# A change to a kernel

A Trainium2 kernel in Tile for eight cores. Each change is traced through the code before it is run; then its result is given, and at the end why.

## The inputs

From the reference program:

~~~python
D_MODEL = 1024
BATCH = 1
SEQ = 1024
DEPTH = 1
ATT_HEADS = 8
ATT_KV_HEADS = 2
ATT_HEAD_DIM = 64
ATT_WIDTH = ATT_HEADS * ATT_HEAD_DIM
WINDOW = 128
ATT_BLOCK = 128
N_BUCKETS = 32
MAX_DISTANCE = 128
ML_HEADS = 4
ML_DQK = 64
ML_DV = 128
ML_WIDTH = ML_HEADS * ML_DV
ML_CHUNK = 64
CONV_K = 4
D_MIX = ATT_WIDTH + ML_WIDTH
IN_SPLITS = [ATT_WIDTH, ATT_KV_HEADS * ATT_HEAD_DIM, ATT_KV_HEADS * ATT_HEAD_DIM,
             ML_HEADS * ML_DQK, ML_HEADS * ML_DQK, ML_WIDTH, ML_WIDTH, ML_HEADS, ML_HEADS]
N_IN = sum(IN_SPLITS)
SPLIT_POINTS = [int(v) for v in np.cumsum(IN_SPLITS)[:-1]]
N_GROUPS = 4
EXPERTS_PER_GROUP = 4
N_EXPERTS = N_GROUPS * EXPERTS_PER_GROUP
TOP_K = 2
D_FF_EXPERT = 512
EPS = 1e-6
kernel_name = "hymba_swa_mlstm_hier_moe"
_drawn_inputs = setup_float32
def setup_float32(seed: int = 0) -> dict:
    key = jax.random.key(0)
    ks = jax.random.split(key, 20)
    f32 = jnp.float32
    nrm = lambda k, shape, s: jax.random.normal(k, shape, f32) * s
    gate_b = jnp.concatenate([
        nrm(ks[9], (DEPTH, ML_HEADS), 0.1),
        jnp.linspace(3.0, 6.0, ML_HEADS, dtype=f32)[None, :] + nrm(ks[10], (DEPTH, ML_HEADS), 0.1)], axis=-1)
    return {
        "x": nrm(ks[0], (BATCH, SEQ, D_MODEL), 1.0),
        "rel_bias": nrm(ks[1], (N_BUCKETS, ATT_HEADS), 0.5),
        "norm_mix_g": 1.0 + nrm(ks[2], (DEPTH, D_MODEL), 0.02),
        "w_in": nrm(ks[3], (DEPTH, D_MODEL, N_IN), D_MODEL ** -0.5),
        "q_norm_g": 1.0 + nrm(ks[4], (DEPTH, ATT_HEAD_DIM), 0.02),
        "k_norm_g": 1.0 + nrm(ks[5], (DEPTH, ATT_HEAD_DIM), 0.02),
        "attn_sink": nrm(ks[6], (DEPTH, ATT_HEADS), 0.5),
        "conv_w": nrm(ks[7], (DEPTH, CONV_K, 2 * ML_HEADS * ML_DQK), CONV_K ** -0.5),
        "conv_b": nrm(ks[8], (DEPTH, 2 * ML_HEADS * ML_DQK), 0.02),
        "gate_b": gate_b,
        "mlstm_norm_g": 1.0 + nrm(ks[11], (DEPTH, ML_WIDTH), 0.02),
        "w_out": nrm(ks[12], (DEPTH, D_MIX, D_MODEL), D_MIX ** -0.5),
        "norm_ffn_g": 1.0 + nrm(ks[13], (DEPTH, D_MODEL), 0.02),
        "w_router_group": nrm(ks[14], (DEPTH, D_MODEL, N_GROUPS), D_MODEL ** -0.5),
        "b_router_group": nrm(ks[15], (DEPTH, N_GROUPS), 0.01),
        "w_router_expert": nrm(ks[16], (DEPTH, D_MODEL, N_EXPERTS), D_MODEL ** -0.5),
        "b_router_expert": nrm(ks[17], (DEPTH, N_EXPERTS), 0.01),
        "w_gate": nrm(ks[18], (DEPTH, N_EXPERTS, D_MODEL, D_FF_EXPERT), D_MODEL ** -0.5),
        "w_up": nrm(jax.random.fold_in(ks[18], 1), (DEPTH, N_EXPERTS, D_MODEL, D_FF_EXPERT), D_MODEL ** -0.5),
        "w_down": nrm(ks[19], (DEPTH, N_EXPERTS, D_FF_EXPERT, D_MODEL), D_FF_EXPERT ** -0.5),
    }
def setup_float32(seed=0):
    import zlib
    import numpy as np
    out = dict(_drawn_inputs(seed))
    spreads = {}
    factors = {'q_norm_g': 6.43,
     'k_norm_g': 6.996,
     'attn_sink': 64.0,
     'conv_b': 2.866,
     'mlstm_norm_g': 10.103,
     'b_router_group': 62.3,
     'b_router_expert': 14.593,
     'norm_ffn_g': 3.235}
    for name, (base, spread) in spreads.items():
        noise = np.random.default_rng([zlib.crc32(name.encode()), seed]).standard_normal(out[name].shape)
        drawn = base * np.exp(spread * noise) if base else spread * noise
        out[name] = __import__('jax').numpy.asarray(drawn.astype(out[name].dtype))
    for name, factor in factors.items():
        out[name] = (out[name] * factor).astype(out[name].dtype)
    return out
def setup_inputs():
    return {k: jnp.asarray(v).astype(jnp.bfloat16) for k, v in setup_float32(0).items()}
~~~

## The kernel

This version passes the check below. Parts that the changes do not touch are left out, as marked.

~~~python
import math
from contextlib import ExitStack
import ml_dtypes
import numpy as np
import concourse.bass as bass
from concourse import mybir
ACT = mybir.ActivationFunctionType
ALU = mybir.AluOpType
AX = mybir.AxisListType
BF = mybir.dt.bfloat16
F32 = mybir.dt.float32
I32 = mybir.dt.int32
U32 = mybir.dt.uint32
GROUPS = [list(range(8))]
NEG = -1.0e30
EPS = 1e-6
CAP = 256
def input_shard_spec():
    ex = (None, ("core_a", "core_b", "hbm"), None, None)
    return {"w_gate": ex, "w_up": ex, "w_down": ex}
def _consts():
    p = np.arange(128)
    big = np.concatenate([np.eye(128), np.eye(128)[::-1], (p[:, None] < p[None, :]).astype(np.float64)], 1)
    small = np.zeros((4, 768), np.float32)
    for h in range(4):
        small[h, h * 128:h * 128 + 128] = -1.0
    for i in range(2):
        small[2 * i, 512 + i * 128:512 + i * 128 + 64] = 1.0
        small[2 * i + 1, 512 + i * 128 + 64:512 + i * 128 + 128] = 1.0
    return big.astype(ml_dtypes.bfloat16), small
def _bucket_onehot():
    n = np.arange(384)
    dist = 255 - n
# ... lines 34 to 45 left out
def kernel(tc, ins, outs):
    nc = tc.nc
    out = outs[0]
    V, A, P, S, T = nc.vector, nc.scalar, nc.gpsimd, nc.sync, nc.tensor
# ... lines 50 to 55 left out
    for c in range(8):
        pc[c, :, :8] = (np.arange(8) < c).astype(np.float32)[None]
        pc[c, :, 8] = 1.0 if c > 0 else 0.0
        pc[c, :, 9] = 0.0 if c > 0 else NEG
    pctab = nc.inline_tensor(pc, name="pctab")
    gr_d = nc.dram_tensor("gr_d", [8, 384], BF)
    t_all = nc.dram_tensor("t_all", [1024, 1024], BF)
    zbuf = nc.dram_tensor("zbuf", [1152, 1024], BF)
    with (
        tc.sbuf_pool(name="cst", bufs=1) as cp,
        tc.sbuf_pool(name="wts", bufs=1) as wp,
        tc.sbuf_pool(name="per", bufs=1) as gp,
        tc.psum_pool(name="psb", bufs=1) as pb,
    ):
        stk = ExitStack()
        sp = stk.enter_context(tc.sbuf_pool(name="ph1", bufs=1))
        pid = S.partition_id()
        W = wp.tile([128, 8, 2312], BF, name="W")
        win = ins["w_in"][0].rearrange("(k p) n -> p k n", p=128)
        def ldw(a, b):
            return S.dma_start(out=W[:, :, a:b], in_=win[:, :, a:b])
        xr = gp.tile([128, 2, 1024], BF, name="xr")
        S.dma_start(out=xr[:, 1, :], in_=ins["x"][0, bass.ds(pid * 128, 128), :])
        cst = cp.tile([128, 384], BF, name="cst")
        A.dma_start(out=cst[:], in_=ctab[:, :])
        prm = cp.tile([32, 128], BF, name="prm")
        V.memset(prm[:], 0.0)
        A.dma_start(out=prm[0:8, :], in_=ins["norm_mix_g"][0, :].rearrange("(k p) -> k p", p=128))
        P.dma_start(out=prm[8:24, :], in_=ins["conv_w"][0].rearrange("j (m p) -> (j m) p", p=128))
        P.dma_start(out=prm[24:28, :], in_=ins["conv_b"][0, :].rearrange("(m p) -> m p", p=128))
# ... lines 86 to 88 left out
        rb = cp.tile([32, 8], BF, name="rb")
        A.dma_start(out=rb[:], in_=ins["rel_bias"][:, :])
        ohs = cp.tile([32, 768], BF, name="ohs")
        A.dma_start(out=ohs[:], in_=ohtab[:, :])
        ldw(2304, 2312)
        ldw(768, 1024)
        S.dma_start(out=xr[:, 0, :], in_=ins["x"][0, bass.ds(((pid + 7) % 8) * 128, 128), :])
        pcs = cp.tile([128, 12], F32, name="pcs")
        S.dma_start(out=pcs[:], in_=pctab[bass.ds(pid, 1), :, :].rearrange("o p f -> (o p) f"))
# ... lines 98 to 102 left out
        gb_i = cp.tile([4, 1], BF, name="gb_i")
        gb_f = cp.tile([4, 1], BF, name="gb_f")
        P.dma_start(out=gb_i[:], in_=ins["gate_b"][0, 0:4].rearrange("(h o) -> h o", o=1))
        P.dma_start(out=gb_f[:], in_=ins["gate_b"][0, 4:8].rearrange("(h o) -> h o", o=1))
        sml = cp.tile([4, 768], F32, name="sml")
        P.dma_start(out=sml[:], in_=stab[:, :])
        sink = cp.tile([128, 8], BF, name="sink")
        P.dma_start(out=sink[:], in_=ins["attn_sink"][0:1, :].to_broadcast([128, 8]))
        mg = cp.tile([128, 512], BF, name="mg")
        P.dma_start(out=mg[:], in_=ins["mlstm_norm_g"][0:1, :].to_broadcast([128, 512]))
        fg = cp.tile([128, 1024], BF, name="fg")
        P.dma_start(out=fg[:], in_=ins["norm_ffn_g"][0:1, :].to_broadcast([128, 1024]))
        rbias = cp.tile([128, 20], BF, name="rbias")
        P.dma_start(out=rbias[:, 0:4], in_=ins["b_router_group"][0:1, :].to_broadcast([128, 4]))
        P.dma_start(out=rbias[:, 4:20], in_=ins["b_router_expert"][0:1, :].to_broadcast([128, 16]))
        wr = cp.tile([128, 8, 20], BF, name="wr")
        P.dma_start(out=wr[:, :, 0:4], in_=ins["w_router_group"][0].rearrange("(k p) n -> p k n", p=128))
        P.dma_start(out=wr[:, :, 4:20], in_=ins["w_router_expert"][0].rearrange("(k p) n -> p k n", p=128))
        idb = cst[:, 0:128]
        flip = cst[:, 128:256]
        idft = cp.tile([128, 128], F32, name="idft")
        V.tensor_copy(idft[:], idb)
        idf = idft[:]
        ones = cp.tile([128, 128], F32, name="ones")
        V.memset(ones[:], 1.0)
        onb = cp.tile([128, 128], BF, name="onb")
        V.memset(onb[:], 1.0)
        e064 = cp.tile([128, 256], F32, name="e064")
# ... lines 131 to 133 left out
        mh = cp.tile([128, 12], F32, name="mh")
        V.memset(mh[:], -0.5)
        mskT = cp.tile([128, 128], BF, name="mskT")
        zero = cp.tile([128, 128], BF, name="zero")
        V.memset(zero[:], 0.0)
        P.affine_select(out=mskT[:], in_=zero[:], pattern=[[1, 128]], compare_op=ALU.is_ge, fill=NEG, base=0, channel_multiplier=-1)
        psn = [0]
        def ps(shape, dt=F32, tag="a", bufs=2):
            psn[0] += 1
            return pb.tile(shape, dt, name=f"ps{psn[0]}", tag=tag, bufs=bufs)
        pp_ = ps([128, 32], BF, tag="a")
        T.transpose(pp_[:], prm[:], idb[0:32, 0:32])
        par = cp.tile([128, 32], F32, name="par")
        V.tensor_copy(par[:], pp_[:])
        gg = cp.tile([128, 1], F32, name="gg")
# ... lines 149 to 151 left out
        grs = cp.tile([8, 384], BF, name="grs")
        V.tensor_tensor(grs[:], grp[:], ohs[0:8, 384:768], op=ALU.add)
        A.dma_start(out=gr_d[:, :], in_=grs[:])
        bias = cp.tile([128, 8, 256], BF, name="bias")
        S.dma_start(out=bias[:], in_=bass.AP(tensor=gr_d, offset=0, ap=[[1, 128], [384, 8], [1, 256]]))
        V.tensor_scalar(bias[:, :, 0:128], bias[:, :, 0:128], pcs[:, 9:10], None, op0=ALU.add)
        WO = wp.tile([128, 8, 1024], BF, name="WO")
        wo = ins["w_out"][0].rearrange("(k p) n -> p k n", p=128)
        S.dma_start(out=WO[:, 0:4, :], in_=wo[:, 0:4, :])
        S.dma_start(out=WO[:, 4:8, :], in_=wo[:, 4:8, :])
        ssx = sp.tile([128, 2], F32, name="ssx")
        rx = sp.tile([128, 2], F32, name="rx")
        junk = gp.tile([128, 1024], F32, name="junk")
        for b in (1, 0):
            A.activation(junk[:], xr[:, b, :], ACT.Square, accum_out=ssx[:, b:b + 1])
        def rsqrt(dst, src, scale):
            V.tensor_scalar(dst, src, scale, EPS, op0=ALU.mult, op1=ALU.add)
            P.tensor_tensor(dst, dst, mh[:, 0:src.shape[1]], op=ALU.pow)
        rsqrt(rx[:], ssx[:], 1.0 / 1024)
        hi = sp.tile([128, 8, 256], BF, name="hi")
        lo = sp.tile([128, 8, 256], BF, name="lo")
        for b in (1, 0):
            for kk in range(2):
# ... lines 175 to 179 left out
                xg = sp.tile([128, 4, 128], F32, name="xg", bufs=2)
# ... lines 181 to 183 left out
        dg = sp.tile([128, 256], F32, name="dg")
# ... lines 185 to 188 left out
        rbc = sp.tile([128, 256], F32, name="rbc")
        V.tensor_copy(rbc[:], prb[:])
        def projT(pst, c0, m, toks):
            n = 0
            for k in range(8):
                for h in (hi, lo):
                    T.matmul(pst, lhsT=W[:, k, c0:c0 + m], rhs=h[:, k, toks], start=(n == 0), stop=(n == 15))
                    n += 1
        def projR(pst, c0, w, b):
            n = 0
            for k in range(8):
                for h in (hi, lo):
                    T.matmul(pst, lhsT=h[:, k, b * 128:b * 128 + 128], rhs=W[:, k, c0:c0 + w], start=(n == 0), stop=(n == 15))
                    n += 1
# ... lines 203 to 207 left out
        gt = sp.tile([128, 128], F32, name="gt")
        V.memset(gt[:], 0.0)
        ip = sp.tile([4, 128], F32, name="ip")
        fp = sp.tile([4, 128], F32, name="fp")
# ... lines 212 to 215 left out
        af = sp.tile([4, 128], F32, name="af")
# ... lines 217 to 219 left out
        lf = sp.tile([4, 128], F32, name="lf")
        V.scalar_tensor_tensor(lf[:], fp[:], 0.0, af[:], op0=ALU.min, op1=ALU.subtract)
        Fl = sp.tile([4, 128], F32, name="Fl")
        cm = sp.tile([4, 128], F32, name="cm")
# ... lines 224 to 231 left out
        gT = sp.tile([128, 128], F32, name="gT")
        V.tensor_copy(gT[:], pgt[:])
        mloc = sp.tile([128, 4], F32, name="mloc")
        V.tensor_tensor(mloc[:], gT[:, 32:36], gT[:, 64:68], op=ALU.add)
        wsx = sp.tile([128, 4], F32, name="wsx")
# ... lines 237 to 243 left out
        DT = sp.tile([128, 512], F32, name="DT")
# ... lines 245 to 247 left out
        qk = sp.tile([128, 4, 131], F32, name="qk")
        cv = sp.tile([128, 4, 128], F32, name="cv")
        en = sp.tile([128, 4, 128], F32, name="en")
        qkT = sp.tile([128, 4, 128], F32, name="qkT")
# ... lines 252 to 270 left out
        vm = sp.tile([128, 4, 129], F32, name="vm")
        V.memset(vm[:, :, 128:129], 1.0)
        A.activation(vm[:, :, 0:128], pv[:].rearrange("p (h v) -> p h v", h=4), ACT.Copy, scale=rx[:, 1:2])
        kw = sp.tile([128, 4, 64], F32, name="kw")
# ... lines 275 to 279 left out
        ux = sp.tile([128, 2, 132], F32, name="ux")
        V.memset(ux[:, :, 131:132], 0.0)
        agr = sp.tile([4, 2], F32, name="agr")
# ... lines 283 to 293 left out
        uall = sp.tile([128, 8, 264], F32, name="uall")
        with tc.collective(replica_groups=GROUPS, shared_outs=[uall[:]], sems=1) as cc:
            (rs,) = cc.sems
            inc = st_send = cc.remote_dma_broadcast_einops(uall[:], ux[:].rearrange("p a b -> p (a b)"), remote_sem=rs, repeat="R p f -> S p R f")
            cc.wait_inc(rs, inc, acquire=[uall[:]])
        def after(inst, dep):
            tc.add_manual_dep(inst.ins, dep.ins.name, mybir.DependencyInfo(mybir.DependencyClass.Sync, mybir.DependencyReason.DATA), reason="pace")
        WG, WU, WD = [], [], []
        for e in range(2):
            g = wp.tile([128, 8, 512], BF, name=f"wg{e}")
            u = wp.tile([128, 8, 512], BF, name=f"wu{e}")
            d = wp.tile([128, 4, 1024], BF, name=f"wd{e}")
            for t_, n_ in ((g, "w_gate"), (u, "w_up"), (d, "w_down")):
                i_ = S.dma_start(out=t_[:], in_=ins[n_][0, e].rearrange("(k p) n -> p k n", p=128))
                if e == 0 and n_ == "w_gate":
                    after(i_, cc.last_trigger)
            WG.append(g), WU.append(u), WD.append(d)
        zt = cp.tile([128, 2048], BF, name="zt")
        V.memset(zt[:], 0.0)
        zv = zbuf[0:1024, :].rearrange("(a p two) d -> a p (two d)", p=128, two=2)
        for i in range(4):
            S.dma_start(out=zv[i], in_=zt[:])
        pst = ps([128, 512], tag="a")
        pst2 = ps([128, 512], tag="a")
        for h in range(4):
            i, q0 = h // 2, (h % 2) * 64
            dst = pst if q0 == 0 else pst2
            T.matmul(dst[:, i * 128:i * 128 + 128], lhsT=qkT[q0:q0 + 64, 2 + i, :], rhs=qkT[q0:q0 + 64, i, :], start=True, stop=True)
        SD = sp.tile([128, 4, 128], F32, name="SD")
        for par_, src in ((0, pst), (1, pst2)):
            V.scalar_tensor_tensor(SD[:, par_::2, :], src[:, 0:256].rearrange("p (i t) -> p i t", i=2), 1.0 / 32, DT[:].rearrange("p (h t) -> p h t", h=4)[:, par_::2, :], op0=ALU.mult, op1=ALU.mult)
        ini = sp.tile([128, 4, 129], F32, name="ini")
        for i in range(2):
            pi_ = ps([128, 2, 129], tag="a")
            for h2 in range(2):
                h = 2 * i + h2
                T.matmul(pi_[:, h2, :], lhsT=SD[:, h, :], rhs=vm[:, h, :], start=True, stop=True)
            A.activation(ini[:, 2 * i:2 * i + 2, :], pi_[:], ACT.Copy)
        qkr = sp.tile([128, 12, 64], F32, name="qkr")
        vhi = sp.tile([128, 2, 128], BF, name="vhi")
        vlo = sp.tile([128, 2, 128], BF, name="vlo")
# ... lines 335 to 343 left out
        sq = sp.tile([128, 12, 64], F32, name="sq")
        V.tensor_tensor(sq[:], qkr[:], qkr[:], op=ALU.mult)
        ssq = sp.tile([128, 12], F32, name="ssq")
# ... lines 347 to 349 left out
        qT = sp.tile([128, 4, 128], F32, name="qT")
        kT = sp.tile([128, 256], F32, name="kT")
# ... lines 352 to 360 left out
        mx = sp.tile([128, 8], F32, name="mx")
# ... lines 362 to 369 left out
        nm = sp.tile([128, 8], F32, name="nm")
        V.tensor_scalar(nm[:], mx[:], -1.0, None, op0=ALU.mult)
        es = sp.tile([128, 8], F32, name="es")
        V.tensor_tensor(es[:], sink[:], mx[:], op=ALU.subtract)
        A.activation(es[:], es[:], ACT.Exp)
        sm = sp.tile([128, 8], F32, name="sm")
        Pm = sp.tile([128, 8, 256], BF, name="Pm")
# ... lines 377 to 380 left out
        mix = gp.tile([128, 1024], F32, name="mix")
        PT = sp.tile([128, 16, 128], BF, name="PT")
# ... lines 383 to 399 left out
        hrx = sp.tile([128, 1], F32, name="hrx")
        V.tensor_scalar(hrx[:], rx[:, 1:2], 0.5, None, op0=ALU.mult)
        og = sp.tile([128, 512], F32, name="og")
# ... lines 403 to 406 left out
        gm = sp.tile([128, 2, 8], F32, name="gm")
        V.tensor_tensor(gm[:], ua[:, :, :, 130], pcs[:, 0:8].unsqueeze(1).to_broadcast([128, 2, 8]), op=ALU.mult)
        pf = sp.tile([128, 2, 8], F32, name="pf")
        for i in range(2):
            V.tensor_tensor_scan(pf[:, i, :], ones[:, 0:8], gm[:, i, :], 0.0, op0=ALU.mult, op1=ALU.add)
        tot = sp.tile([128, 2], F32, name="tot")
        V.tensor_copy(tot[:], pf[:, :, 7])
        val = sp.tile([128, 2, 8], F32, name="val")
        nmsk = sp.tile([128, 8], F32, name="nmsk")
# ... lines 416 to 420 left out
        mi = sp.tile([128, 2], F32, name="mi")
# ... lines 422 to 425 left out
        ci = sp.tile([128, 2, 129], F32, name="ci")
# ... lines 427 to 433 left out
        mfl = sp.tile([128, 4], F32, name="mfl")
        V.tensor_tensor(mfl[:].rearrange("p (i two) -> p two i", two=2), pmi[:].rearrange("p (two i) -> p two i", two=2), gT[:, 32:36].rearrange("p (i two) -> p two i", two=2), op=ALU.add)
        mr = sp.tile([128, 4], F32, name="mr")
        V.tensor_tensor(mr[:], mfl[:], mloc[:], op=ALU.max)
        ex = sp.tile([128, 12], F32, name="ex")
# ... lines 439 to 442 left out
        nu = sp.tile([128, 4, 129], F32, name="nu")
# ... lines 444 to 449 left out
        den = sp.tile([128, 4], F32, name="den")
# ... lines 451 to 455 left out
        ssh = sp.tile([128, 4], F32, name="ssh")
# ... lines 457 to 462 left out
        stk = ExitStack()
        sp = stk.enter_context(tc.sbuf_pool(name="ph2", bufs=1, reuse_waits="tile"))
        kp = stk.enter_context(tc.sbuf_pool(name="wrk", bufs=2, reuse_waits="tile"))
        def split_T(src, name):
            h_ = sp.tile([128, 1024], BF, name=name + "h")
            l_ = sp.tile([128, 1024], BF, name=name + "l")
            hT = sp.tile([128, 8, 128], BF, name=name + "hT")
            lT = sp.tile([128, 8, 128], BF, name=name + "lT")
            for half in range(2):
                sl = slice(half * 512, half * 512 + 512)
                A.activation(h_[:, sl], src[:, sl], ACT.Copy)
                V.tensor_tensor(l_[:, sl], src[:, sl], h_[:, sl], op=ALU.subtract)
                for a, aT in ((h_, hT), (l_, lT)):
                    pt = ps([128, 4, 128], BF, tag="a")
                    for k in range(4):
                        c0 = half * 512 + k * 128
                        T.transpose(pt[:, k, :], a[:, c0:c0 + 128], idb)
                    if a is h_:
                        A.activation(aT[:, half * 4:half * 4 + 4, :], pt[:], ACT.Copy)
                    else:
                        V.tensor_copy(aT[:, half * 4:half * 4 + 4, :], pt[:])
            return h_, hT, lT
        _, mhT, mlT = split_T(mix, "mx_")
        x1 = gp.tile([128, 1024], F32, name="x1")
        px1 = [ps([128, 512], tag="s", bufs=4) for _ in range(2)]
        for kh in range(2):
            for nh in range(2):
                for k in range(kh * 4, kh * 4 + 4):
                    for m_ in (mhT, mlT):
                        T.matmul(px1[nh][:], lhsT=m_[:, k, :], rhs=WO[:, k, nh * 512:nh * 512 + 512], start=(k == 0 and m_ is mhT), stop=(k == 7 and m_ is mlT))
        for nh in range(2):
            V.tensor_tensor(x1[:, nh * 512:nh * 512 + 512], px1[nh][:], xr[:, 1, nh * 512:nh * 512 + 512], op=ALU.add)
        ss2 = sp.tile([128, 1], F32, name="ss2")
        A.activation(junk[:], x1[:], ACT.Square, accum_out=ss2[:])
        rsqrt(ss2[:], ss2[:], 1.0 / 1024)
        tt = sp.tile([128, 1024], F32, name="tt")
        V.scalar_tensor_tensor(tt[:], x1[:], ss2[:], fg[:], op0=ALU.mult, op1=ALU.mult)
        th, thT, tlT = split_T(tt, "t_")
        plg = ps([128, 20], tag="a")
        n = 0
        for k in range(8):
            for m_ in (thT, tlT):
                T.matmul(plg[:], lhsT=m_[:, k, :], rhs=wr[:, k, :], start=(n == 0), stop=(n == 15))
                n += 1
        lg = sp.tile([128, 20], F32, name="lg")
        V.tensor_tensor(lg[:], plg[:], rbias[:], op=ALU.add)
        gmx = sp.tile([128, 1], F32, name="gmx")
        V.reduce_max(gmx[:], lg[:, 0:4], axis=AX.X)
        ngm = sp.tile([128, 1], F32, name="ngm")
        V.tensor_scalar(ngm[:], gmx[:], -1.0, None, op0=ALU.mult)
        ge = sp.tile([128, 4], F32, name="ge")
        gs = sp.tile([128, 1], F32, name="gs")
        A.activation(ge[:], lg[:, 0:4], ACT.Exp, bias=ngm[:], accum_out=gs[:])
        goh = sp.tile([128, 4], F32, name="goh")
        V.tensor_scalar(goh[:], lg[:, 0:4], gmx[:], None, op0=ALU.is_ge)
        V.tensor_scalar(goh[:], goh[:], -1.0, -NEG, op0=ALU.add, op1=ALU.mult)
        em = sp.tile([128, 4, 4], F32, name="em")
        V.tensor_tensor(em[:], lg[:, 4:20].rearrange("p (g e) -> p g e", g=4), goh[:].unsqueeze(2).to_broadcast([128, 4, 4]), op=ALU.add)
        top = sp.tile([128, 8], F32, name="top")
        emf = em[:].rearrange("p g e -> p (g e)")
        V.max(top[:], emf)
        w12 = sp.tile([128, 2], F32, name="w12")
        dl = sp.tile([128, 1], F32, name="dl")
        V.tensor_tensor(dl[:], top[:, 1:2], top[:, 0:1], op=ALU.subtract)
        A.activation(dl[:], dl[:], ACT.Exp)
        V.scalar_tensor_tensor(w12[:, 0:1], dl[:], 1.0, gs[:], op0=ALU.add, op1=ALU.mult)
        V.reciprocal(w12[:, 0:1], w12[:, 0:1])
        V.tensor_tensor(w12[:, 1:2], w12[:, 0:1], dl[:], op=ALU.mult)
        comb = sp.tile([128, 16], F32, name="comb")
        c2 = sp.tile([128, 16], F32, name="c2")
        V.tensor_scalar(comb[:], emf, top[:, 0:1], w12[:, 0:1], op0=ALU.is_equal, op1=ALU.mult)
        V.tensor_scalar(c2[:], emf, top[:, 1:2], w12[:, 1:2], op0=ALU.is_equal, op1=ALU.mult)
        V.tensor_tensor(comb[:], comb[:], c2[:], op=ALU.add)
        call = sp.tile([128, 8, 16], F32, name="call")
        with tc.collective(replica_groups=GROUPS, shared_outs=[t_all[:, :], call[:]], sems=2) as cc:
            r0, r1 = cc.sems
            i0 = cc.remote_dma_broadcast_einops(t_all[:, :], th[:], remote_sem=r0, repeat="R p f -> S (R p) f")
            i1 = cc.remote_dma_broadcast_einops(call[:], comb[:], remote_sem=r1, repeat="R p f -> S p R f")
            cc.wait_inc(r0, i0, acquire=[t_all[:, :]])
            cc.wait_inc(r1, i1, acquire=[call[:]])
        io = sp.tile([128, 128], F32, name="io")
        P.iota(io[:], [[1, 128]], base=0, channel_multiplier=0, allow_small_or_imprecise_dtypes=True)
        tokid = sp.tile([128, 8], F32, name="tokid")
        P.iota(tokid[:], [[128, 8]], base=0, channel_multiplier=1, allow_small_or_imprecise_dtypes=True)
        j128 = sp.tile([128, 8], F32, name="j128")
        P.iota(j128[:], [[128, 8]], base=0, channel_multiplier=0, allow_small_or_imprecise_dtypes=True)
        padc = sp.tile([128, 1], F32, name="padc")
        P.iota(padc[:], [[1, 1]], base=1024, channel_multiplier=1, allow_small_or_imprecise_dtypes=True)
        pidv = V.partition_id()
        my = sp.tile([128, 2, 8], F32, name="my")
        V.tensor_copy(my[:].rearrange("p e s -> p s e"), call[:, :, bass.ds(pidv * 2, 2)])
        mk = sp.tile([128, 2, 8], BF, name="mk")
        V.tensor_scalar(mk[:], my[:], 0.0, None, op0=ALU.is_gt)
        cmk = sp.tile([128, 2, 8], BF, name="cmk")
        for e in range(2):
            V.tensor_tensor_scan(cmk[:, e, :], onb[:, 0:8], mk[:, e, :], 0.0, op0=ALU.mult, op1=ALU.add)
        cex = sp.tile([128, 2, 8], BF, name="cex")
        V.tensor_tensor(cex[:], cmk[:], mk[:], op=ALU.subtract)
        ppos = ps([128, 16], tag="a")
        T.matmul(ppos[:], lhsT=cst[:, 256:384], rhs=mk[:].rearrange("p e s -> p (e s)"), start=True, stop=False)
        T.matmul(ppos[:], lhsT=onb[:], rhs=cex[:].rearrange("p e s -> p (e s)"), start=False, stop=True)
        pcn = ps([128, 16], tag="a")
        T.matmul(pcn[:], lhsT=onb[:], rhs=cmk[:].rearrange("p e s -> p (e s)"), start=True, stop=True)
        cnt = sp.tile([128, 2], F32, name="cnt")
        V.tensor_copy(cnt[:], pcn[:].rearrange("p (e s) -> p e s", e=2)[:, :, 7])
        cmx = sp.tile([128, 1], F32, name="cmx")
        V.reduce_max(cmx[:], cnt[:], axis=AX.X)
        cmi = sp.tile([128, 1], I32, name="cmi")
        V.tensor_copy(cmi[:], cmx[:])
        pos = sp.tile([128, 16], F32, name="pos")
        V.scalar_tensor_tensor(pos[:], mk[:].rearrange("p e s -> p (e s)"), -4096.0, ppos[:], op0=ALU.mult, op1=ALU.add)
        V.tensor_scalar(pos[:], pos[:], 4096.0, None, op0=ALU.add)
        gej = sp.tile([128, 16, 8], F32, name="gej")
        V.tensor_tensor(gej[:], pos[:].unsqueeze(2).to_broadcast([128, 16, 8]), j128[:].unsqueeze(1).to_broadcast([128, 16, 8]), op=ALU.is_ge)
        tl = sp.tile([128, 16], F32, name="tl")
        V.reduce_sum(tl[:], gej[:], axis=AX.X)
        pm = sp.tile([128, 16], F32, name="pm")
        V.tensor_scalar(tl[:], tl[:], -1.0, -128.0, op0=ALU.add, op1=ALU.mult)
        V.tensor_tensor(pm[:], pos[:], tl[:], op=ALU.add)
        thj = sp.tile([128, 16, 8], F32, name="thj")
        V.tensor_tensor(thj[:, :, 0:7], gej[:, :, 0:7], gej[:, :, 1:8], op=ALU.subtract)
        V.tensor_copy(thj[:, :, 7:8], gej[:, :, 7:8])
        tv = sp.tile([128, 16, 3], F32, name="tv")
        V.tensor_copy(tv[:, 0:8, 0], tokid[:])
        V.tensor_copy(tv[:, 8:16, 0], tokid[:])
        V.tensor_copy(tv[:, :, 1], my[:].rearrange("p e s -> p (e s)"))
        V.memset(tv[:, :, 2:3], 1.0)
        vals = sp.tile([128, 16, 3, 8], F32, name="vals")
        for q in range(3):
            V.tensor_tensor(vals[:, :, q, :], thj[:], tv[:, :, q].unsqueeze(2).to_broadcast([128, 16, 8]), op=ALU.mult)
        ohm = sp.tile([128, 16, 128], F32, name="ohm")
        V.tensor_tensor(ohm[:], io[:].unsqueeze(1).to_broadcast([128, 16, 128]), pm[:].unsqueeze(2).to_broadcast([128, 16, 128]), op=ALU.is_equal)
        sidx = sp.tile([128, 2, 8], I32, name="sidx")
        gidx = sp.tile([128, 2, 8], I32, name="gidx")
        wsl = sp.tile([128, 2, 8], F32, name="wsl")
        for e in range(2):
            psl = ps([128, 24], tag="a")
            for s in range(8):
                T.matmul(psl[:], lhsT=ohm[:, e * 8 + s, :], rhs=vals[:, e * 8 + s, :, :].rearrange("p a b -> p (a b)"), start=(s == 0), stop=(s == 7))
            em1 = sp.tile([128, 8], F32, name=f"em1_{e}")
            V.tensor_scalar(em1[:], psl[:, 16:24], -1.0, padc[:], op0=ALU.add, op1=ALU.mult)
            fi = sp.tile([128, 8], F32, name=f"fi_{e}")
            V.tensor_tensor(fi[:], psl[:, 0:8], em1[:], op=ALU.subtract)
            V.tensor_copy(sidx[:, e, :], fi[:])
            V.tensor_copy(gidx[:, e, :], psl[:, 0:8])
            V.tensor_copy(wsl[:, e, :], psl[:, 8:16])
        def expert(e, j0):
            tg = kp.tile([128, 2, 1024], BF, name="tg")
            tT = kp.tile([128, 8, 256], BF, name="tT")
            for jj in range(2):
                P.indirect_dma_start(out=tg[:, jj, :], out_offset=None, in_=t_all[:, :], in_offset=bass.IndirectOffsetOnAxis(ap=gidx[:, e, j0 + jj:j0 + jj + 1].bitcast(U32), axis=0))
                for kk in range(2):
                    pt = ps([128, 4, 128], BF, tag="a")
                    for k in range(4):
                        c0 = (kk * 4 + k) * 128
                        T.transpose(pt[:, k, :], tg[:, jj, c0:c0 + 128], idb)
                    dst = tT[:, kk * 4:kk * 4 + 4, jj * 128:jj * 128 + 128]
                    if kk == 0:
                        A.activation(dst, pt[:], ACT.Copy)
                    else:
                        V.tensor_copy(dst, pt[:])
            hh = kp.tile([128, 4, 256], BF, name="hh")
            for f in range(4):
                pg = ps([128, 512], tag="s", bufs=4)
                for q, w in ((0, WG[e]), (1, WU[e])):
                    for k in range(8):
                        T.matmul(pg[:, q * 256:q * 256 + 256], lhsT=w[:, k, f * 128:f * 128 + 128], rhs=tT[:, k, :], start=(k == 0), stop=(k == 7))
                sg = kp.tile([128, 256], F32, name="sg")
                A.activation(sg[:], pg[:, 0:256], ACT.Silu)
                V.tensor_tensor(hh[:, f, :], sg[:], pg[:, 256:512], op=ALU.mult)
            for jj in range(2):
                yt = kp.tile([128, 1024], BF, name="yt")
                for nh in range(2):
                    py = ps([128, 512], tag="s", bufs=4)
                    for f in range(4):
                        T.matmul(py[:], lhsT=hh[:, f, jj * 128:jj * 128 + 128], rhs=WD[e][:, f, nh * 512:nh * 512 + 512], start=(f == 0), stop=(f == 3))
                    if nh == 0:
                        A.activation(yt[:, 0:512], py[:], ACT.Copy, scale=wsl[:, e, j0 + jj:j0 + jj + 1])
                    else:
                        V.tensor_scalar(yt[:, 512:1024], py[:], wsl[:, e, j0 + jj:j0 + jj + 1], None, op0=ALU.mult)
                P.indirect_dma_start(
                    out=zbuf[:, :], out_offset=bass.IndirectOffsetOnAxis(ap=sidx[:, e, j0 + jj:j0 + jj + 1].bitcast(U32), axis=0),
                    in_=yt[:], in_offset=None, compute_op=ALU.add)
        for e in range(2):
            expert(e, 0)
        nmax = nc.values_load(cmi[0:1, 0:1], min_val=0, max_val=1024)
        for j0 in (2, 4, 6):
            with tc.If(nmax > j0 * 128):
                for e in range(2):
                    expert(e, j0)
        yall = W[:, :, 0:1024]
        with tc.collective(replica_groups=GROUPS, shared_outs=[yall], sems=1) as cc:
            (rs,) = cc.sems
            inc = cc.remote_dma_broadcast_einops(yall, zbuf[0:1024, :], remote_sem=rs, rearrange="R (S t) d -> S t R d")
            cc.wait_inc(rs, inc, acquire=[yall])
        fin = sp.tile([128, 1024], BF, name="fin")
        for nh in range(2):
            sl = slice(nh * 512, nh * 512 + 512)
            pf_ = ps([128, 512], tag="s", bufs=4)
            for r in range(8):
                T.matmul(pf_[:], lhsT=idb, rhs=yall[:, r, sl], start=(r == 0), stop=(r == 7))
            V.tensor_tensor(fin[:, sl], pf_[:], x1[:, sl], op=ALU.add)
        fall = W[:, :, 1024:2048]
        with tc.collective(replica_groups=GROUPS, shared_outs=[fall], sems=1) as cc:
            (rs,) = cc.sems
            inc = cc.remote_dma_broadcast_einops(fall, fin[:], remote_sem=rs, repeat="R p f -> S p R f")
            cc.wait_inc(rs, inc, acquire=[fall])
        S.dma_start(out=out[0].rearrange("(r p) d -> p r d", p=128), in_=fall)
        stk.close()
~~~

## The check

Each version is built for the chip and then run in the instruction-level simulator with its race detector on. The run must end, and the outputs must be finite and agree with the reference within bounds. A version can fail by a data race, a semaphore race, a deadlock, NaN or inf, wrong values, a read of memory that it has not written, or a refusal by the build. The simulator fills memory that was never written with NaN and refuses most reads of bytes that still belong to an earlier tile. Tile gives a tile its slot at its first write; tiles of one tag take their slots in the order in which the code first writes them, while other ready work may be reordered; a deadlock over slots is found when the kernel is built.

## Change 1, to the kernel above

~~~diff
--- before.py
+++ after.py
@@ -16,8 +16,7 @@
 EPS = 1e-6
 CAP = 256
 def input_shard_spec():
-    ex = (None, ("core_a", "core_b", "hbm"), None, None)
-    return {"w_gate": ex, "w_up": ex, "w_down": ex}
+    return {}
 def _consts():
     p = np.arange(128)
     big = np.concatenate([np.eye(128), np.eye(128)[::-1], (p[:, None] < p[None, :]).astype(np.float64)], 1)
@@ -60,7 +59,7 @@
     pctab = nc.inline_tensor(pc, name="pctab")
     gr_d = nc.dram_tensor("gr_d", [8, 384], BF)
     t_all = nc.dram_tensor("t_all", [1024, 1024], BF)
-    zbuf = nc.dram_tensor("zbuf", [1152, 1024], BF)
+    zb = [nc.dram_tensor(f"zb{i}", [1152, 512], BF) for i in range(2)]
     with (
         tc.sbuf_pool(name="cst", bufs=1) as cp,
         tc.sbuf_pool(name="wts", bufs=1) as wp,
@@ -304,15 +303,15 @@
             u = wp.tile([128, 8, 512], BF, name=f"wu{e}")
             d = wp.tile([128, 4, 1024], BF, name=f"wd{e}")
             for t_, n_ in ((g, "w_gate"), (u, "w_up"), (d, "w_down")):
-                i_ = S.dma_start(out=t_[:], in_=ins[n_][0, e].rearrange("(k p) n -> p k n", p=128))
+                i_ = S.dma_start(out=t_[:], in_=ins[n_][0, bass.ds(pid + 8 * e, 1), :, :].rearrange("o (k p) n -> p (o k) n", p=128))
                 if e == 0 and n_ == "w_gate":
                     after(i_, cc.last_trigger)
             WG.append(g), WU.append(u), WD.append(d)
         zt = cp.tile([128, 2048], BF, name="zt")
         V.memset(zt[:], 0.0)
-        zv = zbuf[0:1024, :].rearrange("(a p two) d -> a p (two d)", p=128, two=2)
-        for i in range(4):
-            S.dma_start(out=zv[i], in_=zt[:])
+        for zz in zb:
+            for a in range(2):
+                S.dma_start(out=zz[a * 512:a * 512 + 512, :].rearrange("(p a) d -> p (a d)", a=4), in_=zt[:])
         pst = ps([128, 512], tag="a")
         pst2 = ps([128, 512], tag="a")
         for h in range(4):
@@ -496,7 +495,9 @@
         A.activation(junk[:], x1[:], ACT.Square, accum_out=ss2[:])
         rsqrt(ss2[:], ss2[:], 1.0 / 1024)
         tt = sp.tile([128, 1024], F32, name="tt")
-        V.scalar_tensor_tensor(tt[:], x1[:], ss2[:], fg[:], op0=ALU.mult, op1=ALU.mult)
+        for nh in range(2):
+            sl = slice(nh * 512, nh * 512 + 512)
+            V.tensor_tensor(tt[:, sl], x1[:, sl], fg[:, sl], op=ALU.mult)
         th, thT, tlT = split_T(tt, "t_")
         plg = ps([128, 20], tag="a")
         n = 0
@@ -505,7 +506,7 @@
                 T.matmul(plg[:], lhsT=m_[:, k, :], rhs=wr[:, k, :], start=(n == 0), stop=(n == 15))
                 n += 1
         lg = sp.tile([128, 20], F32, name="lg")
-        V.tensor_tensor(lg[:], plg[:], rbias[:], op=ALU.add)
+        V.scalar_tensor_tensor(lg[:], plg[:], ss2[:], rbias[:], op0=ALU.mult, op1=ALU.add)
         gmx = sp.tile([128, 1], F32, name="gmx")
         V.reduce_max(gmx[:], lg[:, 0:4], axis=AX.X)
         ngm = sp.tile([128, 1], F32, name="ngm")
@@ -533,89 +534,98 @@
         V.tensor_scalar(comb[:], emf, top[:, 0:1], w12[:, 0:1], op0=ALU.is_equal, op1=ALU.mult)
         V.tensor_scalar(c2[:], emf, top[:, 1:2], w12[:, 1:2], op0=ALU.is_equal, op1=ALU.mult)
         V.tensor_tensor(comb[:], comb[:], c2[:], op=ALU.add)
-        call = sp.tile([128, 8, 16], F32, name="call")
+        mk = sp.tile([128, 16], BF, name="mk")
+        V.tensor_scalar(mk[:], comb[:], 0.0, None, op0=ALU.is_gt)
+        pps = ps([128, 32], tag="a")
+        T.matmul(pps[:, 0:16], lhsT=cst[:, 256:384], rhs=mk[:], start=True, stop=True)
+        T.matmul(pps[:, 16:32], lhsT=onb[:], rhs=mk[:], start=True, stop=True)
+        snd = sp.tile([128, 6, 16], BF, name="snd")
+        V.tensor_copy(snd[:, 2, :], comb[:])
+        V.tensor_tensor(snd[:, 3, :], comb[:], snd[:, 2, :], op=ALU.subtract)
+        V.tensor_copy(snd[:, 4, :], ss2[:].to_broadcast([128, 16]))
+        V.tensor_tensor(snd[:, 5, :], ss2[:].to_broadcast([128, 16]), snd[:, 4, :], op=ALU.subtract)
+        V.tensor_copy(snd[:, 1, :], pps[:, 16:32])
+        lp = sp.tile([128, 16], F32, name="lp")
+        V.scalar_tensor_tensor(lp[:], mk[:], -8192.0, pps[:, 0:16], op0=ALU.mult, op1=ALU.add)
+        V.scalar_tensor_tensor(snd[:, 0, :], lp[:], 8192.0, snd[:, 1, :], op0=ALU.add, op1=ALU.subtract)
+        call = sp.tile([128, 8, 96], BF, name="call")
         with tc.collective(replica_groups=GROUPS, shared_outs=[t_all[:, :], call[:]], sems=2) as cc:
             r0, r1 = cc.sems
             i0 = cc.remote_dma_broadcast_einops(t_all[:, :], th[:], remote_sem=r0, repeat="R p f -> S (R p) f")
-            i1 = cc.remote_dma_broadcast_einops(call[:], comb[:], remote_sem=r1, repeat="R p f -> S p R f")
+            i1 = cc.remote_dma_broadcast_einops(call[:], snd[:].rearrange("p v e -> p (v e)"), remote_sem=r1, repeat="R p f -> S p R f")
+            cc.wait_inc(r1, i1, acquire=[call[:]])
             cc.wait_inc(r0, i0, acquire=[t_all[:, :]])
-            cc.wait_inc(r1, i1, acquire=[call[:]])
-        io = sp.tile([128, 128], F32, name="io")
+        my = sp.tile([128, 9, 16], F32, name="my")
+        P.iota(my[:, 6, :].rearrange("p (e s) -> p e s", e=2), [[0, 2], [0, 8]], base=0, channel_multiplier=1, allow_small_or_imprecise_dtypes=True)
+        P.iota(my[:, 7, :].rearrange("p (e s) -> p e s", e=2), [[0, 2], [1, 8]], base=0, channel_multiplier=0, allow_small_or_imprecise_dtypes=True)
+        V.memset(my[:, 8, :], 1.0)
+        io = sp.tile([128, 128], BF, name="io")
         P.iota(io[:], [[1, 128]], base=0, channel_multiplier=0, allow_small_or_imprecise_dtypes=True)
-        tokid = sp.tile([128, 8], F32, name="tokid")
-        P.iota(tokid[:], [[128, 8]], base=0, channel_multiplier=1, allow_small_or_imprecise_dtypes=True)
-        j128 = sp.tile([128, 8], F32, name="j128")
-        P.iota(j128[:], [[128, 8]], base=0, channel_multiplier=0, allow_small_or_imprecise_dtypes=True)
         padc = sp.tile([128, 1], F32, name="padc")
         P.iota(padc[:], [[1, 1]], base=1024, channel_multiplier=1, allow_small_or_imprecise_dtypes=True)
         pidv = V.partition_id()
-        my = sp.tile([128, 2, 8], F32, name="my")
-        V.tensor_copy(my[:].rearrange("p e s -> p s e"), call[:, :, bass.ds(pidv * 2, 2)])
-        mk = sp.tile([128, 2, 8], BF, name="mk")
-        V.tensor_scalar(mk[:], my[:], 0.0, None, op0=ALU.is_gt)
-        cmk = sp.tile([128, 2, 8], BF, name="cmk")
+        cv_ = call[:].rearrange("p s (ve c) -> p s ve c", c=8)[:, :, :, bass.ds(pidv, 1)].rearrange("p s ve o -> p s (ve o)")
+        V.tensor_copy(my[:, 0:6, :].rearrange("p v (e s) -> p s (v e)", e=2), cv_)
+        inc = sp.tile([128, 2, 8], F32, name="inc")
         for e in range(2):
-            V.tensor_tensor_scan(cmk[:, e, :], onb[:, 0:8], mk[:, e, :], 0.0, op0=ALU.mult, op1=ALU.add)
-        cex = sp.tile([128, 2, 8], BF, name="cex")
-        V.tensor_tensor(cex[:], cmk[:], mk[:], op=ALU.subtract)
-        ppos = ps([128, 16], tag="a")
-        T.matmul(ppos[:], lhsT=cst[:, 256:384], rhs=mk[:].rearrange("p e s -> p (e s)"), start=True, stop=False)
-        T.matmul(ppos[:], lhsT=onb[:], rhs=cex[:].rearrange("p e s -> p (e s)"), start=False, stop=True)
-        pcn = ps([128, 16], tag="a")
-        T.matmul(pcn[:], lhsT=onb[:], rhs=cmk[:].rearrange("p e s -> p (e s)"), start=True, stop=True)
-        cnt = sp.tile([128, 2], F32, name="cnt")
-        V.tensor_copy(cnt[:], pcn[:].rearrange("p (e s) -> p e s", e=2)[:, :, 7])
-        cmx = sp.tile([128, 1], F32, name="cmx")
-        V.reduce_max(cmx[:], cnt[:], axis=AX.X)
-        cmi = sp.tile([128, 1], I32, name="cmi")
-        V.tensor_copy(cmi[:], cmx[:])
+            V.tensor_tensor_scan(inc[:, e, :], ones[:, 0:8], my[:, 1, e * 8:e * 8 + 8], 0.0, op0=ALU.mult, op1=ALU.add)
         pos = sp.tile([128, 16], F32, name="pos")
-        V.scalar_tensor_tensor(pos[:], mk[:].rearrange("p e s -> p (e s)"), -4096.0, ppos[:], op0=ALU.mult, op1=ALU.add)
-        V.tensor_scalar(pos[:], pos[:], 4096.0, None, op0=ALU.add)
-        gej = sp.tile([128, 16, 8], F32, name="gej")
-        V.tensor_tensor(gej[:], pos[:].unsqueeze(2).to_broadcast([128, 16, 8]), j128[:].unsqueeze(1).to_broadcast([128, 16, 8]), op=ALU.is_ge)
-        tl = sp.tile([128, 16], F32, name="tl")
-        V.reduce_sum(tl[:], gej[:], axis=AX.X)
-        pm = sp.tile([128, 16], F32, name="pm")
-        V.tensor_scalar(tl[:], tl[:], -1.0, -128.0, op0=ALU.add, op1=ALU.mult)
-        V.tensor_tensor(pm[:], pos[:], tl[:], op=ALU.add)
-        thj = sp.tile([128, 16, 8], F32, name="thj")
-        V.tensor_tensor(thj[:, :, 0:7], gej[:, :, 0:7], gej[:, :, 1:8], op=ALU.subtract)
-        V.tensor_copy(thj[:, :, 7:8], gej[:, :, 7:8])
-        tv = sp.tile([128, 16, 3], F32, name="tv")
-        V.tensor_copy(tv[:, 0:8, 0], tokid[:])
-        V.tensor_copy(tv[:, 8:16, 0], tokid[:])
-        V.tensor_copy(tv[:, :, 1], my[:].rearrange("p e s -> p (e s)"))
-        V.memset(tv[:, :, 2:3], 1.0)
-        vals = sp.tile([128, 16, 3, 8], F32, name="vals")
-        for q in range(3):
-            V.tensor_tensor(vals[:, :, q, :], thj[:], tv[:, :, q].unsqueeze(2).to_broadcast([128, 16, 8]), op=ALU.mult)
-        ohm = sp.tile([128, 16, 128], F32, name="ohm")
-        V.tensor_tensor(ohm[:], io[:].unsqueeze(1).to_broadcast([128, 16, 128]), pm[:].unsqueeze(2).to_broadcast([128, 16, 128]), op=ALU.is_equal)
-        sidx = sp.tile([128, 2, 8], I32, name="sidx")
-        gidx = sp.tile([128, 2, 8], I32, name="gidx")
-        wsl = sp.tile([128, 2, 8], F32, name="wsl")
-        for e in range(2):
-            psl = ps([128, 24], tag="a")
-            for s in range(8):
-                T.matmul(psl[:], lhsT=ohm[:, e * 8 + s, :], rhs=vals[:, e * 8 + s, :, :].rearrange("p a b -> p (a b)"), start=(s == 0), stop=(s == 7))
-            em1 = sp.tile([128, 8], F32, name=f"em1_{e}")
-            V.tensor_scalar(em1[:], psl[:, 16:24], -1.0, padc[:], op0=ALU.add, op1=ALU.mult)
-            fi = sp.tile([128, 8], F32, name=f"fi_{e}")
-            V.tensor_tensor(fi[:], psl[:, 0:8], em1[:], op=ALU.subtract)
-            V.tensor_copy(sidx[:, e, :], fi[:])
-            V.tensor_copy(gidx[:, e, :], psl[:, 0:8])
-            V.tensor_copy(wsl[:, e, :], psl[:, 8:16])
-        def expert(e, j0):
-            tg = kp.tile([128, 2, 1024], BF, name="tg")
+        V.tensor_tensor(pos[:], my[:, 0, :], inc[:].rearrange("p e s -> p (e s)"), op=ALU.add)
+        def slots(j0):
+            if j0:
+                pj = kp.tile([128, 16], F32, name="pj")
+                V.tensor_scalar(pj[:], pos[:], -128.0 * j0, None, op0=ALU.add)
+            else:
+                pj = pos
+            g = kp.tile([128, 16], F32, name="g")
+            V.tensor_scalar(g[:], pj[:], 128.0, None, op0=ALU.is_ge)
+            pm = kp.tile([128, 16], BF, name="pm")
+            V.scalar_tensor_tensor(pm[:], g[:], -128.0, pj[:], op0=ALU.mult, op1=ALU.add)
+            ohm = kp.tile([128, 16, 128], BF, name="ohm", bufs=1)
+            vals = kp.tile([128, 2, 7, 16], BF, name="vals")
+            sidx = kp.tile([128, 2, 2], I32, name="sidx")
+            gidx = kp.tile([128, 2, 2], I32, name="gidx")
+            wsl = kp.tile([128, 2, 2], F32, name="wsl")
+            rsl = kp.tile([128, 2, 2], F32, name="rsl")
+            for e in range(2):
+                es_ = slice(e * 8, e * 8 + 8)
+                V.tensor_tensor(ohm[:, es_, :], io[:].unsqueeze(1).to_broadcast([128, 8, 128]), pm[:, es_].unsqueeze(2).to_broadcast([128, 8, 128]), op=ALU.is_equal)
+                if e == 0:
+                    V.tensor_tensor(vals[:, 1, :, :], my[:, 2:9, :], g[:].unsqueeze(1).to_broadcast([128, 7, 16]), op=ALU.mult)
+                    V.tensor_tensor(vals[:, 0, :, :], my[:, 2:9, :], vals[:, 1, :, :], op=ALU.subtract)
+            for e in range(2):
+                psl = ps([128, 2, 7], tag="a")
+                for s_ in range(8):
+                    T.matmul(psl[:], lhsT=ohm[:, e * 8 + s_, :], rhs=vals[:, :, :, e * 8 + s_], start=(s_ == 0), stop=(s_ == 7))
+                sl_ = kp.tile([128, 2, 7], F32, name="sl_")
+                V.tensor_copy(sl_[:], psl[:])
+                V.scalar_tensor_tensor(gidx[:, e, :], sl_[:, :, 5], 128.0, sl_[:, :, 4], op0=ALU.mult, op1=ALU.add)
+                V.tensor_tensor(rsl[:, e, :], sl_[:, :, 2], sl_[:, :, 3], op=ALU.add)
+                V.tensor_tensor(wsl[:, e, :], sl_[:, :, 0], sl_[:, :, 1], op=ALU.add)
+                fi = kp.tile([128, 2], F32, name="fi")
+                V.scalar_tensor_tensor(fi[:], sl_[:, :, 5], 128.0, sl_[:, :, 4], op0=ALU.mult, op1=ALU.add)
+                em1 = kp.tile([128, 2], F32, name="em1")
+                V.tensor_scalar(em1[:], sl_[:, :, 6], -1.0, padc[:], op0=ALU.add, op1=ALU.mult)
+                V.tensor_tensor(sidx[:, e, :], fi[:], em1[:], op=ALU.subtract)
+            return gidx, sidx, wsl, rsl
+        def gather(ix):
+            tgs = []
+            for e in range(2):
+                for jj in range(2):
+                    tg = kp.tile([128, 1024], BF, name="tg", bufs=4)
+                    P.indirect_dma_start(out=tg[:], out_offset=None, in_=t_all[:, :], in_offset=bass.IndirectOffsetOnAxis(ap=ix[0][:, e, jj:jj + 1].bitcast(U32), axis=0))
+                    tgs.append(tg)
+            return tgs
+        def up(e, tgs, ix):
             tT = kp.tile([128, 8, 256], BF, name="tT")
             for jj in range(2):
-                P.indirect_dma_start(out=tg[:, jj, :], out_offset=None, in_=t_all[:, :], in_offset=bass.IndirectOffsetOnAxis(ap=gidx[:, e, j0 + jj:j0 + jj + 1].bitcast(U32), axis=0))
+                tn = kp.tile([128, 1024], BF, name="tn")
+                V.tensor_scalar(tn[:], tgs[e * 2 + jj][:], ix[3][:, e, jj:jj + 1], None, op0=ALU.mult)
                 for kk in range(2):
                     pt = ps([128, 4, 128], BF, tag="a")
                     for k in range(4):
                         c0 = (kk * 4 + k) * 128
-                        T.transpose(pt[:, k, :], tg[:, jj, c0:c0 + 128], idb)
+                        T.transpose(pt[:, k, :], tn[:, c0:c0 + 128], idb)
                     dst = tT[:, kk * 4:kk * 4 + 4, jj * 128:jj * 128 + 128]
                     if kk == 0:
                         A.activation(dst, pt[:], ACT.Copy)
@@ -630,42 +640,61 @@
                 sg = kp.tile([128, 256], F32, name="sg")
                 A.activation(sg[:], pg[:, 0:256], ACT.Silu)
                 V.tensor_tensor(hh[:, f, :], sg[:], pg[:, 256:512], op=ALU.mult)
-            for jj in range(2):
-                yt = kp.tile([128, 1024], BF, name="yt")
-                for nh in range(2):
-                    py = ps([128, 512], tag="s", bufs=4)
-                    for f in range(4):
-                        T.matmul(py[:], lhsT=hh[:, f, jj * 128:jj * 128 + 128], rhs=WD[e][:, f, nh * 512:nh * 512 + 512], start=(f == 0), stop=(f == 3))
-                    if nh == 0:
-                        A.activation(yt[:, 0:512], py[:], ACT.Copy, scale=wsl[:, e, j0 + jj:j0 + jj + 1])
-                    else:
-                        V.tensor_scalar(yt[:, 512:1024], py[:], wsl[:, e, j0 + jj:j0 + jj + 1], None, op0=ALU.mult)
-                P.indirect_dma_start(
-                    out=zbuf[:, :], out_offset=bass.IndirectOffsetOnAxis(ap=sidx[:, e, j0 + jj:j0 + jj + 1].bitcast(U32), axis=0),
-                    in_=yt[:], in_offset=None, compute_op=ALU.add)
-        for e in range(2):
-            expert(e, 0)
+            return hh
+        def down(nh, e, jj, hh, ix):
+            py = ps([128, 512], tag="s", bufs=4)
+            for f in range(4):
+                T.matmul(py[:], lhsT=hh[:, f, jj * 128:jj * 128 + 128], rhs=WD[e][:, f, nh * 512:nh * 512 + 512], start=(f == 0), stop=(f == 3))
+            yt = kp.tile([128, 512], BF, name="yt", bufs=4)
+            if jj == 0:
+                A.activation(yt[:], py[:], ACT.Copy, scale=ix[2][:, e, jj:jj + 1])
+            else:
+                V.tensor_scalar(yt[:], py[:], ix[2][:, e, jj:jj + 1], None, op0=ALU.mult)
+            i_ = P.indirect_dma_start(
+                out=zb[nh][:, :], out_offset=bass.IndirectOffsetOnAxis(ap=ix[1][:, e, jj:jj + 1].bitcast(U32), axis=0),
+                in_=yt[:], in_offset=None)
+            tc.declare_no_dep(i_.ins, group=f"z{nh}", reason="rows apart")
+            tc.add_to_no_dep_group(f"z{nh}", i_.ins)
+        ix = slots(0)
+        tgs = gather(ix)
+        cmx = sp.tile([1, 1], F32, name="cmx")
+        V.tensor_tensor(cmx[:], inc[0:1, 0, 7:8], inc[0:1, 1, 7:8], op=ALU.max)
+        cmi = sp.tile([1, 1], I32, name="cmi")
+        V.tensor_copy(cmi[:], cmx[:])
+        hhs = [up(e, tgs, ix) for e in range(2)]
+        for nh in range(2):
+            for e in range(2):
+                for jj in range(2):
+                    down(nh, e, jj, hhs[e], ix)
         nmax = nc.values_load(cmi[0:1, 0:1], min_val=0, max_val=1024)
-        for j0 in (2, 4, 6):
-            with tc.If(nmax > j0 * 128):
+        with tc.If(nmax > 256):
+            for j0 in (2, 4, 6):
+                ix2 = slots(j0)
+                tg2 = gather(ix2)
                 for e in range(2):
-                    expert(e, j0)
-        yall = W[:, :, 0:1024]
-        with tc.collective(replica_groups=GROUPS, shared_outs=[yall], sems=1) as cc:
-            (rs,) = cc.sems
-            inc = cc.remote_dma_broadcast_einops(yall, zbuf[0:1024, :], remote_sem=rs, rearrange="R (S t) d -> S t R d")
-            cc.wait_inc(rs, inc, acquire=[yall])
-        fin = sp.tile([128, 1024], BF, name="fin")
+                    h2 = up(e, tg2, ix2)
+                    for nh in range(2):
+                        for jj in range(2):
+                            down(nh, e, jj, h2, ix2)
+        yall = [W[:, :, 0:512], W[:, :, 512:1024]]
+        with tc.collective(replica_groups=GROUPS, shared_outs=yall, sems=2) as cc:
+            incs = [cc.remote_dma_broadcast_einops(yall[nh], zb[nh][0:1024, :], remote_sem=cc.sems[nh], rearrange="R (S t) d -> S t R d") for nh in range(2)]
+            for nh in range(2):
+                cc.wait_inc(cc.sems[nh], incs[nh], acquire=[yall[nh]])
+        fall = [W[:, :, 1024:1536], W[:, :, 1536:2048]]
+        fins = []
         for nh in range(2):
             sl = slice(nh * 512, nh * 512 + 512)
+            fin = sp.tile([128, 512], BF, name=f"fin{nh}")
             pf_ = ps([128, 512], tag="s", bufs=4)
             for r in range(8):
-                T.matmul(pf_[:], lhsT=idb, rhs=yall[:, r, sl], start=(r == 0), stop=(r == 7))
-            V.tensor_tensor(fin[:, sl], pf_[:], x1[:, sl], op=ALU.add)
-        fall = W[:, :, 1024:2048]
-        with tc.collective(replica_groups=GROUPS, shared_outs=[fall], sems=1) as cc:
-            (rs,) = cc.sems
-            inc = cc.remote_dma_broadcast_einops(fall, fin[:], remote_sem=rs, repeat="R p f -> S p R f")
-            cc.wait_inc(rs, inc, acquire=[fall])
-        S.dma_start(out=out[0].rearrange("(r p) d -> p r d", p=128), in_=fall)
+                T.matmul(pf_[:], lhsT=idb, rhs=yall[nh][:, r, :], start=(r == 0), stop=(r == 7))
+            V.tensor_tensor(fin[:], pf_[:], x1[:, sl], op=ALU.add)
+            fins.append(fin)
+        with tc.collective(replica_groups=GROUPS, shared_outs=fall, sems=2) as cc:
+            incs = [cc.remote_dma_broadcast_einops(fall[nh], fins[nh][:], remote_sem=cc.sems[nh], repeat="R p f -> S p R f") for nh in range(2)]
+            for nh in range(2):
+                cc.wait_inc(cc.sems[nh], incs[nh], acquire=[fall[nh]])
+        for nh in range(2):
+            S.dma_start(out=out[0].rearrange("(r p) d -> p r d", p=128)[:, :, nh * 512:nh * 512 + 512], in_=fall[nh])
         stk.close()
~~~

### Trace

1. The hunks, in order.
 - `input_shard_spec` returns `{}`.
 - `zbuf` becomes two DRAM tensors `zb[0..1]` of [1152, 512].
 - Expert weights are read at `pid + 8 * e`, and the zero fill covers both `zb`.
 - `tt` loses the `ss2` factor, which moves to `lg` and to the gathered rows.
 - `mk`, `pps`, `snd` and `call` [128, 8, 96] now carry positions, counts, weights and norms.
 - `my`, `inc` and `pos` replace the old position code. `slots`, `gather`, `up` and `down` replace `expert`.
 - Scatters become plain writes inside no-dep groups `z0` and `z1`.
 - One `If` replaces three, and the last two collectives are split by column half.

2. Expert ownership. With no sharding each core sees 16 experts. Core 0 takes 0 and 8, core 3 takes 3 and 11, core 7 takes 7 and 15. The index `pid + 8 * e` peaks at 15, in bounds. In `snd` the flat index is v*16 + expert, and `(ve c)` with c=8 gives ve = 2v + e at c = pid. For core 3, e=1, v=2 this is 2*16 + 11 = 43 = 5*8 + 3. The table and the weights agree.

3. Zero fill. Each `zz[a*512:a*512+512, :]` is viewed as [128, 4*512], matching `zt` of 2048 columns. The trips a=0 and a=1 cover rows 0 to 1023. Rows 1024 to 1151 stay unfilled, and the final exchange reads only `zb[nh][0:1024, :]`, so no unwritten row is read.

4. The moved norm. `lg` becomes plg*ss2 + rbias, equal to the old logits up to rounding. `scalar_tensor_tensor` takes one PSUM tensor, one [128, 1] scalar and one SBUF tensor, which is legal on VectorE. Gathered rows are multiplied by `ix[3]`, rebuilt from the bf16 high and low parts of `ss2`. One extra bf16 rounding of the expert input remains, small.

5. `pps`. Two `start=True` matmuls hit one bank, columns 0-15 and then 16-31. Does the second spoil the first? The Trainium skill's PSUM page says first_mm clears bits and not data. The first group is one matmul and already finished, so its data stay.

6. Positions. For a chosen token, `snd[:, 0, :]` is prefix - count, between -128 and -1, exact in bf16. `inc` is the inclusive count over source cores, so `pos` = prefix + earlier cores' counts. With counts 10 and 12, a token of core 1 with prefix 3 gives 3 - 12 + 22 = 13 = 10 + 3, correct. An unchosen token sits near 8192; bf16 rounding by tens leaves it far above every slot.

7. `slots(0)`. pos 5 gives g=0, pm=5; pos 133 gives g=1, pm=5. Both match row 5 of `ohm`, but `vals[:, 1]` carries only g=1 and `vals[:, 0]` the rest, so the two columns separate. pos 256 gives pm=128, matching no iota entry. For j0=2, pos 255 gives pm=-1, no match; for j0=6, pos 1023 gives pj=255, g=1, pm=127. The seven fields of `my[:, 2:9, :]` are w high, w low, r high, r low, p, s and 1. The reads at 0+1, 2+3, 4, 5 and 6 fit. Every byte of `my` is written first: 0-5 by the copy, 6 and 7 by iota, 8 by memset.

8. Count for the `If`. `inc[0:1, e, 7:8]` is a full total, since `onb` puts column sums on every partition. `cmi` [1, 1] is written before `values_load`. A total above 256 runs all three trips, and empty slots gather row 0 scaled by 0.

9. Slots of tiles. `hh` has two buffers and both are held through eight `down` calls, which need no third. `tg` has four and `gather` writes four; `up` reads them. `yt` has four, and the fifth write waits for the first scatter. `ohm` with one buffer is rewritten after its matmuls. `psl` and `pt` rotate over two banks of tag "a" in code order. No cycle appears. The fp32 `ohm` (8192 bytes) leaves and a 4096-byte one enters, while `tn` adds 4096 bytes, so space does not grow there.

10. Plain scatter instead of add. May one token row be written twice on one core? The masked `em` keeps both experts of a token in one group of four consecutive experts. Core c owns c and c+8, two groups apart. So a token reaches one core through at most one expert and one slot, and live rows are written once.

11. Pad rows. An empty slot has field 6 equal to 0, so em1 = -(1024 + p) and sidx = 1024 + p. This address depends on p alone, not on e or jj. Within one DMA the pad rows are distinct. Across DMAs: 2048 selections over 8 cores give 256 per core on average, while slots(0) offers 512. A core at or below average has at least 256 empty slots, over 128 pad rows. Say counts are 130 and 120: e=0 jj=1 leaves p=2..127 empty, and e=1 jj=1 leaves all 128 empty. Both scatters write rows 1026 to 1151 of the same `zb[nh]`.

12. Does anything order those two scatters? `tc.declare_no_dep(i_.ins, group=f"z{nh}", reason="rows apart")` removes the edge between members. Both issue from `P`, but the Trainium skill's DMA page says two DMAs through one engine are not ordered in their writes; only the completion semaphore orders them. `yt` with four buffers holds all four nh=0 scatters at once, so slot reuse adds no wait. The stated reason "rows apart" holds for rows below 1024 and fails for pad rows. The values are zeros and nobody reads them, so the output is unhurt; the access pair is nonetheless unordered.

13. Final exchanges. `yall[nh]` and `fall[nh]` are disjoint column ranges of `W`, each with its own semaphore and acquire. The matmuls read `yall[nh][:, r, :]`, 512 columns, one bank. `fin0` and `fin1` are separate tiles. The stores cover 0-511 and 512-1023.

14. Weighing. Values, bounds, space and slot order all close. The remaining fault is step 12: on the average load some core must send two unordered writes to one pad row, on any schedule. Whether the declared group also silences the race detector is not printed, and that is the main chance of a pass. The forecast is a DRAM write-write race on `zb` pad rows between scatters of one group.

Verdict before the run: it fails with a data race (chance of passing: 45 in 100).

### Result

The version failed with a data race.

~~~text
concourse.bass_interp.WorkerRaceCondition: Worker process crashed during simulation: 1 (exit code 1), 2 (exit code 1), 3 (exit code 1), 4 (exit code 1), 5 (exit code 1), 6 (exit code 1), 7 (exit code 1), 8 (exit code 1)
Worker 1 raised bass_rust.RaceCondition: Single-core race (core 0)
WRITE(zb0) without proper synchronization with prior op WRITE(zb0) that updates DMASW4_88 to 48, but this WRITE only waited on DMASW4_88 >= 32. Both are SDMA packets (numbered per (queue, engine) ring, over the whole run, in the order their producers registered them): prior is packet #20 on SWDGE queue 0 (qPoolDynamic) engine 10; current is packet #21 on SWDGE queue 0 (qPoolDynamic) engine 10: same ring (engine 10), but no packet from #20 up to (not including) #21 carries DMB or WB, and a bit on the later packet itself orders nothing before it. Remedy: DMB or WB on the earlier packet (or one b [cut]
Prior Instruction I-1288 :  PL DMACopy wait:S[Activation_88]>=70 out=[dt.bfloat16@zb0_set:[[512, 1152], [1, 512]]] in=[dt.bfloat16@yt_1284_set:[[512, 128], [1, 512]], dt.uint32@sidx_993_set:[[4, 128], [1, 1]], R[Pool_last_index_1286]] queue=qPoolDynamic mode=Copy oob_is_err=True cce_op=AluOpType.bypass single_packet=False ant_dge_precooked=False  update:S[DMASW4_88]+=16 layer=timed_kernel
Current Instruction I-1298 :  PL DMACopy wait:S[DVE_88]>=226 out=[dt.bfloat16@zb0_set:[[512, 1152], [1, 512]]] in=[dt.bfloat16@yt_1294_set:[[512, 128], [1, 512]], dt.uint32@sidx_993_set+1:[[4, 128], [1, 1]], R[Pool_last_index_1296]] queue=qPoolDynamic mode=Copy oob_is_err=True cce_op=AluOpType.bypass single_packet=False ant_dge_precooked=False  update:S[DMASW5_88]+=16 layer=timed_kernel
E
~~~

## Trying a fix

Step 11 found this fault, and step 12 its missing order. I-1288 and I-1298 write `zb0` through `sidx_993_set` and `sidx_993_set+1`: e=0, jj=0 and jj=1, likely with fewer than 128 tokens. The second waited only for DMASW4_88 >= 32, not 48. Each scatter needs its own pad rows, in the `If` trips too.

~~~diff
--- before.py
+++ after.py
@@ -60,5 +60,5 @@
     gr_d = nc.dram_tensor("gr_d", [8, 384], BF)
     t_all = nc.dram_tensor("t_all", [1024, 1024], BF)
-    zb = [nc.dram_tensor(f"zb{i}", [1152, 512], BF) for i in range(2)]
+    zb = [nc.dram_tensor(f"zb{i}", [3072, 512], BF) for i in range(2)]
     with (
         tc.sbuf_pool(name="cst", bufs=1) as cp,
@@ -562,6 +562,6 @@
         io = sp.tile([128, 128], BF, name="io")
         P.iota(io[:], [[1, 128]], base=0, channel_multiplier=0, allow_small_or_imprecise_dtypes=True)
-        padc = sp.tile([128, 1], F32, name="padc")
-        P.iota(padc[:], [[1, 1]], base=1024, channel_multiplier=1, allow_small_or_imprecise_dtypes=True)
+        padc = sp.tile([128, 16], F32, name="padc")
+        P.iota(padc[:], [[128, 16]], base=1024, channel_multiplier=1, allow_small_or_imprecise_dtypes=True)
         pidv = V.partition_id()
         cv_ = call[:].rearrange("p s (ve c) -> p s ve c", c=8)[:, :, :, bass.ds(pidv, 1)].rearrange("p s ve o -> p s (ve o)")
@@ -606,5 +606,5 @@
                 V.scalar_tensor_tensor(fi[:], sl_[:, :, 5], 128.0, sl_[:, :, 4], op0=ALU.mult, op1=ALU.add)
                 em1 = kp.tile([128, 2], F32, name="em1")
-                V.tensor_scalar(em1[:], sl_[:, :, 6], -1.0, padc[:], op0=ALU.add, op1=ALU.mult)
+                V.scalar_tensor_tensor(em1[:], sl_[:, :, 6], -1.0, padc[:, 2 * j0 + 2 * e:2 * j0 + 2 * e + 2], op0=ALU.add, op1=ALU.mult)
                 V.tensor_tensor(sidx[:, e, :], fi[:], em1[:], op=ALU.subtract)
             return gidx, sidx, wsl, rsl
~~~

Column 2*j0 + 2*e + jj runs over 0 to 15, so pad rows run from 1024 to 3071, one block of 128 per scatter into each `zb`. Live rows stay distinct, so no two scatters share bytes. Indices are exact in fp32, and `padc` grows by 60 bytes per partition. Risks: a detector that compares whole tensors, or a lost edge between the group and the zero fill or the final exchange. The first looks unlikely, the second is open. Chance of passing: 77 in 100.

The patched version passed the check.

The pass confirms that separate blocks of pad rows, with the no-dep groups kept, end the reported race, and that the larger `zb` and `padc` build. This cures the fault and adds no waits. It costs 1920 more DRAM rows in each `zb`. The printed counts do not show whether the `If` trips ran, so their 12 blocks are not proven by this run; nor was the patched version run on a chip.

## Why change 1 failed

The deciding rule is in the message and in the Trainium skill's page on DMA: of two writes in one ring, the later is not ordered behind the earlier, and across engines nothing is; a wait on the earlier DMA's completion semaphore orders them. The kernel before the change declared no such group, so Tile ordered its scatters.

By the code a chip would not be harmed (not run): both writes are zeros, and the exchange reads only `zb[nh][0:1024, :]`.

The trace in hindsight. Steps 11 and 12 decided it, and both hold. The counts 130 and 120 in step 11 are an example, which collides at e=0 jj=1 and e=1 jj=1; the reported pair is e=0 jj=0 with e=0 jj=1, by the same mechanism. The result settles step 14's doubt: the declared group does not silence the detector. Step 10's finding, that live rows are written once, fits the patched version, which keeps the group and passes once the pad rows are apart as well.

To carry over. When scatters are declared independent because their rows differ, check the padding indices as well as the live ones, since an address built from the partition alone repeats across DMAs. The declaration removes Tile's ordering, and the detector still compares the writes.
